# Output-projection drain and norm hand-off: squares of the last two pairs, high halves of the first two blocks, placement of one weight split

A Trainium2 kernel in raw Bass, reviewed for correctness before it was run.

## The reference

~~~python
import math
import jax
import jax.numpy as jnp
from jax import lax
import numpy as np
D_MODEL = 2048
BATCH = 1
SEQ = 512
DEPTH = 2
CHUNK = 64
N_MEM = 256
N_EVEN = (DEPTH + 1) // 2
N_ODD = DEPTH // 2
EPS = 1e-6
A_HEADS = 8
A_HEAD_DIM = 128
A_WIDTH = A_HEADS * A_HEAD_DIM
A_CONV = 4
B_HEADS = 8
B_QK_DIM = 64
B_QK_WIDTH = B_HEADS * 2 * B_QK_DIM
B_V_DIM = 2 * B_QK_DIM
B_WIDTH = B_HEADS * B_V_DIM
Q_BLOCK = 128
ROPE_THETA = 10000.0
C_WIDTH = D_MODEL
C_CONV = 3
M_HEADS = 4
M_HEAD_DIM = 128
M_WIDTH = M_HEADS * M_HEAD_DIM
AB_SIZES = (3 * A_WIDTH, A_WIDTH, A_HEADS, A_HEADS, B_QK_WIDTH, B_QK_WIDTH, B_WIDTH, B_WIDTH)
AB_IN = 4 * A_WIDTH + 2 * A_HEADS + 2 * B_QK_WIDTH + 2 * B_WIDTH
AB_OUT = A_WIDTH + B_WIDTH
kernel_name = 'hybrid_gdn_diffattn_shortconv_trunk'
def rms_norm(x, gain):
    xf = x.astype(jnp.float32)
    y = xf * lax.rsqrt(jnp.mean(xf * xf, axis=-1, keepdims=True) + EPS)
    return (y * gain.astype(jnp.float32)).astype(x.dtype)
def l2_normalize(x):
    xf = x.astype(jnp.float32)
    return (xf * lax.rsqrt(jnp.sum(xf * xf, axis=-1, keepdims=True) + EPS)).astype(x.dtype)
def split_sizes(t, sizes):
    return jnp.split(t, np.cumsum(sizes)[:-1].tolist(), axis=-1)
def causal_depthwise_conv(u, w):
    k = w.shape[0]
    return lax.conv_general_dilated(u, w[:, None, :].astype(u.dtype), window_strides=(1,),
                                    padding=[(k - 1, 0)], dimension_numbers=('NWC', 'WIO', 'NWC'),
                                    feature_group_count=u.shape[-1])
def rope_tables(seq, dim):
    inv_freq = ROPE_THETA ** (-jnp.arange(0, dim, 2, dtype=jnp.float32) / dim)
    ang = jnp.arange(seq, dtype=jnp.float32)[:, None] * inv_freq[None, :]
    return jnp.cos(ang), jnp.sin(ang)
def apply_rope(t, cos, sin):
    tf = t.astype(jnp.float32)
    t1, t2 = jnp.split(tf, 2, axis=-1)
    c = cos[None, :, None, None, :]
    s = sin[None, :, None, None, :]
    return jnp.concatenate([t1 * c - t2 * s, t2 * c + t1 * s], axis=-1).astype(t.dtype)
def lambda_init(layer):
    return 0.8 - 0.6 * math.exp(-0.3 * layer)
def gated_delta_rule(q, k, v, g, beta):
    bsz, seq, heads, dk = q.shape
    dv = v.shape[-1]
    n = seq // CHUNK
    f32 = jnp.float32
    def chunks(t):
        t = t.astype(f32).reshape((bsz, n, CHUNK, heads) + t.shape[3:])
        return jnp.moveaxis(t, 3, 1)
    q = chunks(q) * (dk ** -0.5)
    k = chunks(k)
    v = chunks(v)
    g = chunks(g)
    beta = chunks(beta)
    decay = jnp.cumsum(g, axis=-1)
    tril = jnp.tril(jnp.ones((CHUNK, CHUNK), dtype=bool))
    strict = jnp.tril(jnp.ones((CHUNK, CHUNK), dtype=bool), -1)
    diff = decay[..., :, None] - decay[..., None, :]
    gamma = jnp.where(tril, jnp.exp(jnp.where(tril, diff, 0.0)), 0.0)
    k_beta = k * beta[..., None]
    n_mat = jnp.where(strict, jnp.einsum('bhnid,bhnjd->bhnij', k_beta, k) * gamma, 0.0)
    eye = jnp.eye(CHUNK, dtype=f32)
    rhs = jnp.concatenate([v * beta[..., None], k_beta * jnp.exp(decay)[..., None]], axis=-1)
    sol = lax.linalg.triangular_solve(eye + n_mat, rhs, left_side=True, lower=True, unit_diagonal=True)
    u, w = sol[..., :dv], sol[..., dv:]
    qk = jnp.where(tril, jnp.einsum('bhnid,bhnjd->bhnij', q, k) * gamma, 0.0)
    q_dec = q * jnp.exp(decay)[..., None]
    k_dec = k * jnp.exp(decay[..., -1:] - decay)[..., None]
    chunk_decay = jnp.exp(decay[..., -1])
    def step(state, xs):
        qk_i, qd_i, kd_i, u_i, w_i, cd_i = xs
        v_new = u_i - jnp.einsum('bhcd,bhde->bhce', w_i, state)
        o = jnp.einsum('bhcd,bhde->bhce', qd_i, state) + jnp.einsum('bhij,bhje->bhie', qk_i, v_new)
        state = state * cd_i[..., None, None] + jnp.einsum('bhcd,bhce->bhde', kd_i, v_new)
        return state, o
    xs = tuple(jnp.moveaxis(t, 2, 0) for t in (qk, q_dec, k_dec, u, w, chunk_decay))
    state0 = jnp.zeros((bsz, heads, dk, dv), f32)
    _, o = lax.scan(step, state0, xs)
    return jnp.transpose(o, (1, 0, 3, 2, 4)).reshape(bsz, seq, heads, dv)
def differential_attention(q, k, v, lam):
    bsz, seq = q.shape[:2]
    nqb = seq // Q_BLOCK
    scale = B_QK_DIM ** -0.5
    qb = jnp.transpose(q.reshape(bsz, nqb, Q_BLOCK, B_HEADS, 2, B_QK_DIM), (1, 0, 3, 4, 2, 5))
    kt = jnp.transpose(k, (0, 2, 3, 1, 4))
    vt = jnp.transpose(v, (0, 2, 1, 3)).astype(jnp.float32)
    key_chunk = jnp.arange(seq) // CHUNK
    def one_block(args):
        blk, q_blk = args
        s = jnp.einsum('bhmqd,bhmkd->bhmqk', q_blk, kt, preferred_element_type=jnp.float32) * scale
        q_chunk = (blk * Q_BLOCK + jnp.arange(Q_BLOCK)) // CHUNK
        allowed = key_chunk[None, :] <= q_chunk[:, None]
        p = jax.nn.softmax(jnp.where(allowed, s, -jnp.inf), axis=-1)
        a = p[:, :, 0] - lam * p[:, :, 1]
        return jnp.einsum('bhqk,bhkd->bhqd', a, vt)
    o = lax.map(one_block, (jnp.arange(nqb), qb))
    return jnp.transpose(o, (1, 0, 3, 2, 4)).reshape(bsz, seq, B_HEADS, B_V_DIM)
def ab_mixer(h, w_in, conv_w, a_log, dt_bias, a_norm, lam_params, b_norm, w_out, lam_init, cos, sin):
    bsz, seq, _ = h.shape
    qkv_a, z_a, b_a, g_a, q_b, k_b, v_b, z_b = split_sizes(h @ w_in, AB_SIZES)
    qkv_a = jax.nn.silu(causal_depthwise_conv(qkv_a, conv_w))
    q_a, k_a, v_a = jnp.split(qkv_a, 3, axis=-1)
    a_heads = lambda t: t.reshape(bsz, seq, A_HEADS, A_HEAD_DIM)
    q_a = l2_normalize(a_heads(q_a))
    k_a = l2_normalize(a_heads(k_a))
    beta = jax.nn.sigmoid(b_a.astype(jnp.float32))
    log_decay = -jnp.exp(a_log.astype(jnp.float32)) * jax.nn.softplus(g_a.astype(jnp.float32) + dt_bias.astype(jnp.float32))
    o_a = gated_delta_rule(q_a, k_a, a_heads(v_a), log_decay, beta).astype(h.dtype)
    y_a = rms_norm(o_a, a_norm) * jax.nn.silu(a_heads(z_a))
    q_b = apply_rope(q_b.reshape(bsz, seq, B_HEADS, 2, B_QK_DIM), cos, sin)
    k_b = apply_rope(k_b.reshape(bsz, seq, B_HEADS, 2, B_QK_DIM), cos, sin)
    lp = lam_params.astype(jnp.float32)
    lam = jnp.exp(jnp.sum(lp[0] * lp[1])) - jnp.exp(jnp.sum(lp[2] * lp[3])) + lam_init
    o_b = differential_attention(q_b, k_b, v_b.reshape(bsz, seq, B_HEADS, B_V_DIM), lam).astype(h.dtype)
    y_b = rms_norm(o_b, b_norm) * (1.0 - lam_init) * jax.nn.silu(z_b.reshape(bsz, seq, B_HEADS, B_V_DIM))
    y = jnp.concatenate([y_a.reshape(bsz, seq, A_WIDTH), y_b.reshape(bsz, seq, B_WIDTH)], axis=-1)
    return y @ w_out
def conv_mixer(h, w_in, conv_w, w_out):
    u, b_gate, c_gate, z = jnp.split(h @ w_in, 4, axis=-1)
    y = b_gate * causal_depthwise_conv(c_gate * u, conv_w)
    return (y * jax.nn.silu(z)) @ w_out
def memory_cross_attention(h, mem_h, w_q, w_kv, w_o):
    bsz, seq, _ = h.shape
    n_mem = mem_h.shape[1]
    q, z = jnp.split(h @ w_q, 2, axis=-1)
    k, v = jnp.split(mem_h @ w_kv, 2, axis=-1)
    q = q.reshape(bsz, seq, M_HEADS, M_HEAD_DIM)
    k = k.reshape(bsz, n_mem, M_HEADS, M_HEAD_DIM)
    v = v.reshape(bsz, n_mem, M_HEADS, M_HEAD_DIM)
    s = jnp.einsum('bshd,bmhd->bhsm', q, k, preferred_element_type=jnp.float32) * (M_HEAD_DIM ** -0.5)
    p = jax.nn.softmax(s, axis=-1)
    o = jnp.einsum('bhsm,bmhd->bshd', p.astype(v.dtype), v).reshape(bsz, seq, M_WIDTH)
    return (o * jax.nn.silu(z)) @ w_o
def setup_inputs(seed: int = 0) -> dict:
    key = jax.random.key(seed)
    ks = jax.random.split(key, 22)
    f32 = jnp.float32
    def normal(k, shape, scale):
        return jax.random.normal(k, shape, f32) * scale
    def gain(k, shape):
        return 1.0 + normal(k, shape, 0.05)
    dt = jnp.exp(jax.random.uniform(ks[10], (N_EVEN, A_HEADS), f32, math.log(1e-3), math.log(1e-1)))
    return {
        'x': normal(ks[0], (BATCH, SEQ, D_MODEL), 1.0),
        'mem': normal(ks[1], (BATCH, N_MEM, D_MODEL), 1.0),
        'norm_pre': gain(ks[2], (DEPTH, D_MODEL)),
        'norm_post': gain(ks[3], (DEPTH, D_MODEL)),
        'xattn_norm_pre': gain(ks[4], (DEPTH, D_MODEL)),
        'xattn_norm_post': gain(ks[5], (DEPTH, D_MODEL)),
        'mem_norm': gain(ks[6], (DEPTH, D_MODEL)),
        'ab_w_in': normal(ks[7], (N_EVEN, D_MODEL, AB_IN), D_MODEL ** -0.5),
        'a_conv': normal(ks[8], (N_EVEN, A_CONV, 3 * A_WIDTH), A_CONV ** -0.5),
        'a_A_log': jnp.log(jax.random.uniform(ks[9], (N_EVEN, A_HEADS), f32, 1.0, 16.0)),
        'a_dt_bias': jnp.log(jnp.expm1(dt)),
        'a_out_norm': gain(ks[11], (N_EVEN, A_HEAD_DIM)),
        'b_lambda': normal(ks[12], (N_EVEN, 4, B_QK_DIM), 0.1),
        'b_out_norm': gain(ks[13], (N_EVEN, B_V_DIM)),
        'ab_w_out': normal(ks[14], (N_EVEN, AB_OUT, D_MODEL), AB_OUT ** -0.5),
        'c_w_in': normal(ks[15], (N_ODD, D_MODEL, 4 * C_WIDTH), D_MODEL ** -0.5),
        'c_conv': normal(ks[16], (N_ODD, C_CONV, C_WIDTH), C_CONV ** -0.5),
        'c_w_out': normal(ks[17], (N_ODD, C_WIDTH, D_MODEL), C_WIDTH ** -0.5),
        'm_w_q': normal(ks[18], (DEPTH, D_MODEL, 2 * M_WIDTH), D_MODEL ** -0.5),
        'm_w_kv': normal(ks[19], (DEPTH, D_MODEL, 2 * M_WIDTH), D_MODEL ** -0.5),
        'm_w_o': normal(ks[20], (DEPTH, M_WIDTH, D_MODEL), M_WIDTH ** -0.5),
    }
def reference(x, mem, norm_pre, norm_post, xattn_norm_pre, xattn_norm_post, mem_norm,
              ab_w_in, a_conv, a_A_log, a_dt_bias, a_out_norm, b_lambda, b_out_norm, ab_w_out,
              c_w_in, c_conv, c_w_out, m_w_q, m_w_kv, m_w_o):
    cos, sin = rope_tables(x.shape[1], B_QK_DIM)
    for layer in range(DEPTH):
        h = rms_norm(x, norm_pre[layer])
        if layer % 2 == 0:
            e = layer // 2
            y = ab_mixer(h, ab_w_in[e], a_conv[e], a_A_log[e], a_dt_bias[e], a_out_norm[e],
                         b_lambda[e], b_out_norm[e], ab_w_out[e], lambda_init(layer), cos, sin)
        else:
            o = layer // 2
            y = conv_mixer(h, c_w_in[o], c_conv[o], c_w_out[o])
        x = x + rms_norm(y, norm_post[layer])
        h = rms_norm(x, xattn_norm_pre[layer])
        m = rms_norm(mem, mem_norm[layer])
        y = memory_cross_attention(h, m, m_w_q[layer], m_w_kv[layer], m_w_o[layer])
        x = x + rms_norm(y, xattn_norm_post[layer])
    return x
_drawn_inputs = setup_inputs
def setup_inputs(seed=0):
    import zlib
    import numpy as np
    out = dict(_drawn_inputs(seed))
    spreads = {}
    factors = {}
    for name, (base, spread) in spreads.items():
        noise = np.random.default_rng([zlib.crc32(name.encode()), seed]).standard_normal(out[name].shape)
        drawn = base * np.exp(spread * noise) if base else spread * noise
        out[name] = jnp.asarray(drawn.astype(out[name].dtype))
    for name, factor in factors.items():
        out[name] = (out[name] * factor).astype(out[name].dtype)
    return out
~~~

## The kernel before

This version passed the check below.

Parts that the change does not touch are left out, as marked.

~~~python
import concourse.bass as bass
import concourse.mybir as mybir
import math
from contextlib import ExitStack
import numpy as np
F32, F32R = mybir.dt.float32, mybir.dt.float32r
ALU, ACT, AX = mybir.AluOpType, mybir.ActivationFunctionType, mybir.AxisListType
P = 128
T, D, MEM = 512, 2048, 256
KT = D // P
TT = T // P
EPS = 1e-6
HEADS, HD = 8, 128
QK = 64
MH = 4
CH = 64
LAM_INIT = 0.8 - 0.6 * math.exp(0.0)
AB_B = 4 * 1024 + 2 * HEADS
RAW_SLOTS, SPLIT_SLOTS = 4, 4
CW = 4 * 256
NEG = -1e30
BASE = 16
LEVELS = (16,)
AB_ITERS = 8
C_AB, P_AB = 0, 0
C_KV, P_KV = C_AB + 16 * AB_ITERS, P_AB + 4 * AB_ITERS
# ... lines 27 to 29 left out
C_C, P_C = C_O0 + 8, P_O0 + 8
# ... lines 31 to 33 left out
CHUNKS = C_O1 + 8
CONST = {}
# ... lines 36 to 40 left out
CONST_W = _at
RESIDENT_W = CONST["cos"][0]
PARAM = {}
# ... lines 44 to 49 left out
PARAM_W = _at
# ... lines 51 to 65 left out
D_HOPS = (["tr", "dk", "qb", "e1", "e2", "vb", "e5"] + [f"{x}{s}" for s in (4, 5) for x in ("p", "y")]
          + ["uw"] + [f"{x}{c}" for c in range(T // CH) for x in ("r", "s")] + ["ft"])
B_HOPS = ["vt"]
# ... lines 69 to 71 left out
C_HOPS = ["s0"] + [x for h in range(MH - 1) for x in (f"t{h}", f"s{h + 1}", f"o{h}")] + [f"t{MH - 1}", f"o{MH - 1}"]
# ... lines 73 to 83 left out
D_PLACES = {"tr": 2, "dk": 7, "qb": 4, "e1": 0, "e2": 4, "vb": 5, "e5": 5, "p": 1, "y4": 3, "y5": 2, "uw": 1, "r0": 2,
            "r": 1, "s0": 2, "s2": 2, "s4": 2, "s6": 2, "s": 1, "s7": 4}
B_REPLY = {"vt": 1.2, "a": 0.8, "a00": 2.0, "a10": 2.0, "b": 1.2, "b03": 1.8, "b13": 1.8, "f": 0.6}
D_SLOTS, B_SLOTS = placed(D_HOPS, 1, D_PLACES), weighted(B_HOPS, 18, 63, B_REPLY)
C_PLACES = {"s0": 5, "t": 0, "s": 2, "o": 2, "t3": 2}
C_SLOTS = placed(C_HOPS, 42, C_PLACES)
LAST_UNITS = ([(f, t) for f in (0, 1) for t in range(TT)] + [(f, t) for f in (2, 3) for t in (0, 1)]
              + [(f, t) for t in (2, 3) for f in (2, 3)])
MEM_TURNS = (2, 7, 8, 9, 10, 11, 12, 13)
TURN_Q, TURN_K = 3, 7
SPLIT_BEHIND = (9, 13)
AHEAD = 2
ACT_AHEAD, VECTOR_AHEAD = (1, 6, 7, 11, 12), (5, 8, 9, 13, 14)
# ... lines 97 to 103 left out
START_SPLITS = {(0, 0): 0, (0, 1): 1, (1, 1): 2, (1, 3): 3, (2, 1): 4, (2, 3): 5, (3, 1): 6, (3, 3): 7}
# ... lines 105 to 114 left out
def build(nc, books, dram):
    ctx = ExitStack()
    with ctx:
        sb = lambda name, width, dt=F32: ctx.enter_context(nc.sbuf_tensor(name, [P, width], dt))
        sem = lambda name: ctx.enter_context(nc.semaphore(name))
        steps = lambda name: Steps(sem(name), books.setdefault(name, {}))
        X = sb("residual", KT * T)
# ... lines 122 to 132 left out
        acc = [ctx.enter_context(nc.psum_tensor(f"acc{n}", [P, T], F32)) for n in range(4)]
        m01 = ctx.enter_context(nc.psum_tensor("m01", [P, 2, T], F32))
        m23 = ctx.enter_context(nc.psum_tensor("m23", [P, 2, T], F32))
        M = [m01[:, 0, :], m01[:, 1, :], m23[:, 0, :], m23[:, 1, :]]
# ... lines 137 to 219 left out
        SM, SA, SV, SG = steps("start_mm"), steps("start_act"), steps("start_vec"), steps("start_pool")
        EA, EV = steps("evac_act"), steps("evac_vec")
        GM, GA, GV, GG = steps("delta_mm"), steps("delta_act"), steps("delta_vec"), steps("delta_pool")
        BM, BA, BV, BG = steps("attn_mm"), steps("attn_act"), steps("attn_vec"), steps("attn_pool")
        MM, MA, MV, MG = steps("mem_mm"), steps("mem_act"), steps("mem_vec"), steps("mem_pool")
        OA, OG = steps("outproj_act"), steps("outproj_pool")
        ZA, ZV = steps("split_act"), steps("split_vec")
        NM, NA, NV, NG = steps("norm_mm"), steps("norm_act"), steps("norm_vec"), steps("norm_pool")
        CM, CA, CV = steps("cross_mm"), steps("cross_act"), steps("cross_vec")
        VA, VV = steps("conv_act"), steps("conv_vec")
        TA, TV = steps("z_act"), steps("z_vec")
        FM, FA, FV, FG = steps("final_mm"), steps("final_act"), steps("final_vec"), steps("final_pool")
        block = ctx.enter_context(nc.Block())
        LAYERS_Q, LAYERS_O, P_Q, P_O = (C_Q0, C_Q1), (C_O0, C_O1), (P_Q0, P_Q1), (P_O0, P_O1)
# ... lines 234 to 340 left out
        def _(act):
# ... lines 342 to 387 left out
            def delta(name, i):
# ... lines 389 to 410 left out
                elif name == "vb":
                    act.wait_ge(*GM("vb", i))
                    act.wait_ge(*GV("v_scale", i))
                    for h in range(2):
                        for t in range(TT):
                            n, o = h * TT + t, slice(h * T + t * P, h * T + (t + 1) * P)
                            act.activation(v_in[:, o], M[2 + h][:, t * P:(t + 1) * P], ACT.Copy,
                                           scale=v_scale[:, n:n + 1]).then_inc(*GA.did("v_in"))
                elif name == "dk":
                    act.wait_ge(*GV("gam", i))
                    act.activation(gam, gam, ACT.Exp).then_inc(*GA.did("gam"))
                elif name[0] == "p":
                    act.wait_ge(*GM(name, i))
                    if name == "p4":
                        act.wait_ge(*GV("t16", i))
                    act.activation(prod, flat(m01), ACT.Copy).then_inc(*GA.did(name))
                elif name == "uw":
                    act.wait_ge(*GM("uw", i))
                    act.activation(wq_w, halves(flat(m23)), ACT.Copy).then_inc(*GA.did("w"))
                    act.activation(u_tok, flat(m01), ACT.Copy).then_inc(*GA.did("u"))
                elif name[0] == "s":
                    c = int(name[1])
# ... lines 433 to 435 left out
                    act.activation(head2(o_tok[qs, :])[:, :, t * P:(t + 1) * P], head2(M[2 + c % 2][qs, 0:2 * HD]),
                                   ACT.Copy).then_inc(*GA.did(f"o{c}"))
                    if c % 2:
                        act.wait_ge(*GA.last())
# ... lines 440 to 443 left out
                elif name == "end":
                    act.wait_ge(*GV("end", i))
                    act.activation(coef, minus_half[:, 0:1], ACT.Copy).then_inc(*GA.did("end"))
            def attn(name, i):
                if name in ("begin", "begin_k"):
# ... lines 449 to 458 left out
                elif name == "vt":
                    act.wait_ge(*BM("vt", i))
                    act.activation(v_tok, flat(m01), ACT.Copy).then_inc(*BA.did("v"))
                elif name[0] == "a":
                    h, t = int(name[1]), int(name[2])
# ... lines 464 to 488 left out
            def tanh_conv(it, sec, n):
# ... lines 490 to 492 left out
                act.activation(tanh_t[:, n * T:(n + 1) * T], (qc, kc, vc)[sec][:, n * T:(n + 1) * T], ACT.Tanh,
                               scale=0.5).then_inc(*EA.did(f"t{sec}{n}"))
            def mem_squares(g):
                act.wait_ge(mem_in[g], 16)
                if g:
                    act.wait_ge(*MV(f"sum{g - 1}"))
                act.activation(tanh_t, mem_in_sb[:, 4 * g * MEM:4 * (g + 1) * MEM], ACT.Square)\
                    .then_inc(*MA.did(f"sq{g}"))
            def mem_high(l, g):
                if g == 0 or (l, g) == (0, 4):
                    act.wait_ge(chunk_used, C_KV if l else C_KV - 2 if g else C_KV - 3)
                for k in (2 * g, 2 * g + 1):
                    act.activation(mem_h(H_hi, l, k), mem_k(k), ACT.Copy, scale=pcol("mem_norm", l * KT + k))\
                        .then_inc(*MA.did(f"hi{l}{k}"))
            def ab_round(it, like):
                reply, i = (delta, it - 1) if like <= 4 else (attn, it - 5)
# ... lines 509 to 565 left out
            for it in range(4, AB_ITERS):
                ab_round(it, it)
            def split_input(r, src, c0, first=0, end=KT):
                if first == 0:
                    ZA.round(r)
                if end == KT:
                    split(c0 + 1)
                for k in range(first, end):
                    if k % 2 == 0:
                        if r == 1:
                            act.wait_ge(*VV("y1", k // 2))
                        elif k == KT - 2:
                            act.wait_ge(*BV("y1", 3))
                    act.wait_ge(chunk_used, c0 - 16 if r == 0 and k < 8 else c0 if r == 0 else c0 - 3 + k // 4)
                    act.activation(H_hi[:, k * T:(k + 1) * T], src(k), ACT.Copy).then_inc(*ZA.did(f"hi{k}"))
            def take_values(l):
                pair = P_KV + 3 * l + 2
                act.wait_ge(chunk_used, done_at(pair))
                act.wait_ge(acc_free, 2 * pair)
                act.wait_ge(*MG("pow"))
                act.wait_ge(*MV(f"lo1{4 * l + 11}"))
                for m in range(2):
                    act.activation(mv[:, (l * 2 + m) * MH * HD:(l * 2 + m + 1) * MH * HD], bank(pair, m), ACT.Copy,
                                   scale=t2[:, m:m + 1]).then_inc(acc_free, 1)
            for c in range(32):
                split(C_KV + c + AHEAD)
                if c % 16 >= 8 and c % 2 == 0:
                    split(C_KV + c + AHEAD + 1)
                if c == 16:
                    take_values(0)
                if c < 2:
                    mem_high(0, c + 6)
                if c in MEM_TURNS:
                    mem_high(1, MEM_TURNS.index(c))
                if c in (TURN_Q, TURN_K):
                    attn("begin_k" if c == TURN_K else "begin", 3)
                for name in hops_at(B_HOPS, B_SLOTS, 2 * c, 2 * c + 2):
                    attn(name, 3)
                if c >= 24:
                    split_input(0, xt, C_OUT0, c - 24, c - 23)
            take_values(1)
            def out_square(r, n, pair):
                for j in range(2):
                    final = (n, j) == (7, 1)
                    act.wait_ge(*((chunk_used, done_at(pair)) if final else (acc_free, 2 * pair + j + 1)))
                    if n:
                        act.wait_ge(*OG(f"a{2 * n + j - 2}", r))
                    act.activation(sqt[:, j * T:(j + 1) * T], bank(pair, j) if final else yt(2 * n + j), ACT.Square)\
                        .then_inc(*OA.did(f"s{2 * n + j}"))
            def out_phase(r, c0, p0, per):
                OA.round(r)
                for n in range(8):
                    for c in range(per):
                        split(c0 + per * n + c + 1)
                        if c == 0 and n:
                            out_square(r, n - 1, p0 + n - 1)
                for c in (1, 2):
                    split(c0 + 8 * per + c)
                out_square(r, 7, p0 + 7)
            def norm(r):
                NA.round(r)
                gain = ("x_pre", "norm_pre", "x_pre")[r]
                layer = (0, 1, 1)[r]
                for k in range(KT):
                    act.wait_ge(*(NG(f"x{k}", r) if k > 1 else NV(f"x{k}", r)))
                    if k > 1:
                        act.activation(H_hi[:, k * T:(k + 1) * T], xt(k), ACT.Copy, scale=pcol(gain, layer * KT + k))\
                            .then_inc(*NA.did(f"hi{k}"))
                    act.activation(yt(k), xt(k), ACT.Square).then_inc(*NA.did(f"sq{k}"))
                    split_ahead(split, ACT_AHEAD, k, (C_Q0, C_C, C_Q1)[r])
            def cross(l):
                CA.round(l)
                def gate(n):
                    for h in (2 * n, 2 * n + 1):
                        act.wait_ge(acc_free, 2 * (P_Q[l] + 2 + n) + h % 2 + 1)
                        act.activation(zt(h), cz[:, h * T:(h + 1) * T], ACT.Tanh, scale=0.5).then_inc(*CA.did(f"zt{h}"))
                def outputs(n):
                    act.wait_ge(chunk_used, LAYERS_Q[l] + 13)
                    for h in (2 * n, 2 * n + 1):
                        act.wait_ge(*CV(f"y{h}", l))
                        act.activation(H_hi[:, h * T:(h + 1) * T], cq[:, h * T:(h + 1) * T], ACT.Copy)\
                            .then_inc(*CA.did(f"hi{h}"))
                for c in range(16):
                    split(LAYERS_Q[l] + c + AHEAD)
                    for name in hops_at(C_HOPS, C_SLOTS, 4 * c, 4 * c + 4):
                        h = int(name[1])
                        if name[0] == "s":
                            act.wait_ge(*CV(f"nm{h}", l))
                            for t in range(TT):
                                act.activation(cp[:, t * MEM:(t + 1) * MEM], flat(m01)[:, t * MEM:(t + 1) * MEM],
                                               ACT.Exp, bias=nmx[:, t:t + 1], scale=q_scale[:, t:t + 1],
                                               accum_out=ssum[:, t:t + 1]).then_inc(*CA.did(f"p{h}"))
                        elif name[0] == "t":
                            act.wait_ge(*CM(name, l))
                            act.activation(cpt, flat(m23), ACT.Copy).then_inc(*CA.did(f"t{h}"))
                        else:
                            act.wait_ge(*CM(name, l))
# ... lines 663 to 699 left out
            def last_projection():
                for u, (f, t) in enumerate(LAST_UNITS):
# ... lines 702 to 710 left out
                    for k in (2 * u, 2 * u + 1) if u < 8 else ():
                        act.wait_ge(*FM(f"x{k}"))
                        act.activation(xt(k), M[k % 4], ACT.Copy).then_inc(*FA.did(f"x{k}"))
                act.wait_ge(*FG("pow3"))
                act.wait_ge(*FV("g33"))
                act.activation(token_y(3, 3), token_y(3, 3), ACT.Copy, scale=powed[:, 3:4]).then_inc(*FA.did("y33"))
            last_projection()
        @block.tensor
        def _(pe):
            def rows(out, col, n):
                for t in range(n):
                    last = pe.matmul(out(t), col(t).broadcast_to([P, P]), ident, start=True, stop=True)
                return last
            def chunk(g, pair, kt0, last_kt, width=T, hi=None, lo=None, ready=None, between=None, n=0):
                if isinstance(n, int):
                    g, pair, n = g + 16 * n, pair + 4 * n, 0
# ... lines 727 to 732 left out
                for k in range(4):
# ... lines 734 to 742 left out
                    if k == 3:
                        last.then_inc(chunk_used, 1)
                    if between is not None:
                        between(k)
# ... lines 747 to 778 left out
            def delta(name, i):
# ... lines 780 to 787 left out
                if name == "tr":
                    GM.round(i)
                    pe.wait_ge(*GA("sq", i))
                    if isinstance(i, int) and i == 0:
                        pe.wait_ge(*SA("decays"))
# ... lines 793 to 945 left out
            def value_chunks(g, pair, kt0, l, between):
# ... lines 947 to 951 left out
                for k in range(4):
                    kt = kt0 + k
                    for m in range(2):
# ... lines 955 to 959 left out
                        if (k, m) == (3, 1):
                            last.then_inc(chunk_used, 2)
                        between(2 * k + m)
            def mem_rms(c, k):
# ... lines 964 to 972 left out
            for c in range(32):
# ... lines 974 to 985 left out
                chunk(C_KV + c, P_KV + 3 * l + c % 16 // 4, 4 * (c % 4), KT - 1, width=MEM, between=between,
                      ready=(lambda kt: MV(f"lo{l}{kt}")) if c % 16 < 4 else None,
                      hi=lambda k: mem_h(H_hi, l, k), lo=lambda k: mem_h(H_lo, l, k))
            def ss_part(part, first, final):
                for t in range(TT):
                    last = pe.matmul(M[0][:, t:t + 1], part[:, t * P:(t + 1) * P], ones, start=first and t == 0,
                                     stop=final, skip_group_check=True)
                return last
            def last_chunk(g, pair, kt0, last_kt, r):
# ... lines 995 to 998 left out
                for j in range(2):
# ... lines 1000 to 1006 left out
                    if j == 0:
                        last.then_inc(*NM.did("last0"))
                    else:
                        last.then_inc(chunk_used, 1)
                    if j == int(last_kt < KT - 1):
                        pe.wait_ge(*OG("a13", r))
                        ss_part(acc_sq, True, False)
            def two_chunks(g, pair, ready):
                for half in range(2):
                    for n in range(2):
# ... lines 1017 to 1021 left out
                            pe.wait_ge(*ready(kt))
                            x = slice(kt * T, (kt + 1) * T)
                            for j in range(2):
                                o = s * CW + kt * 256 + j * P
                                pe.matmul(bank(pair + n, j), w_hi[:, o:o + P], H_hi[:, x], start=kt == 0, stop=False)
                                pe.matmul(bank(pair + n, j), w_hi[:, o:o + P], H_lo[:, x], start=False, stop=False)
                                last = pe.matmul(bank(pair + n, j), w_lo[:, o:o + P], H_hi[:, x], start=False, stop=kt == 3)
                        if half == 1:
                            last.then_inc(chunk_used, 1)
            def out_phase(r, c0, p0, per, ready):
                NM.round(r)
                if per == 1:
                    two_chunks(c0, p0, ready)
                for n in range(0 if per > 1 else 2, 8):
                    for c in range(per):
                        if n == 7 and c == per - 1:
                            last_chunk(c0 + per * n + c, p0 + n, 4 * c, 4 * per - 1, r)
                        else:
                            chunk(c0 + per * n + c, p0 + n, 4 * c, 4 * per - 1, ready=ready if n == 0 else None)
            def norm(r):
                pe.wait_ge(*OA("s14", r))
                ss_part(sqt[:, 0:T], False, False)
                pe.wait_ge(*OA("s15", r))
                ss_part(sqt[:, T:2 * T], False, True).then_inc(*NM.did("ss"))
                pe.wait_ge(*NG("pow", r))
                rows(lambda t: M[1][:, t * P:(t + 1) * P], lambda t: powed[:, t:t + 1], TT).then_inc(*NM.did("rows"))
            def opening(r, c0, p0):
                high = lambda kt: NA(f"hi{kt}", r) if kt > 1 else NV(f"hi{kt}", r)
                pe.wait_ge(acc_free, 2 * p0)
                for q in range(4):
                    pe.wait_ge(lo_ready, c0 + 2 * q + 2)
                    for k in range(4):
                        kt = 4 * q + k
                        x = slice(kt * T, (kt + 1) * T)
                        at_ = lambda n, j: ((c0 + 2 * q + n) % SPLIT_SLOTS) * CW + k * 256 + j * P
                        pe.wait_ge(*high(kt))
                        if kt == KT - 1:
                            pe.wait_ge(*NV(f"lo{kt}", r))
                            for n, j in ((0, 0), (0, 1), (1, 0), (1, 1)):
                                o = at_(n, j)
                                pe.matmul(bank(p0 + n, j), w_hi[:, o:o + P], H_hi[:, x], start=False, stop=False)
                                pe.matmul(bank(p0 + n, j), w_lo[:, o:o + P], H_hi[:, x], start=False, stop=False)
                                last = pe.matmul(bank(p0 + n, j), w_hi[:, o:o + P], H_lo[:, x], start=False, stop=True)
                                if j == 1:
                                    last.then_inc(chunk_used, 1)
                            continue
                        for n, j in ((0, 0), (0, 1), (1, 0), (1, 1)):
                            o = at_(n, j)
                            pe.matmul(bank(p0 + n, j), w_hi[:, o:o + P], H_hi[:, x], start=kt == 0, stop=False)
                            pe.matmul(bank(p0 + n, j), w_lo[:, o:o + P], H_hi[:, x], start=False, stop=False)
                        pe.wait_ge(*NV(f"lo{kt}", r))
                        for n, j in ((0, 0), (0, 1), (1, 0), (1, 1)):
                            o = at_(n, j)
                            last = pe.matmul(bank(p0 + n, j), w_hi[:, o:o + P], H_lo[:, x], start=False,
                                             stop=kt == KT - 1)
                            if k == 3 and j == 1:
                                last.then_inc(chunk_used, 1)
            def next_rms(r, c, k):
                if (c, k) == (9, 3):
                    pe.wait_ge(*NV("sum", r))
                    for t in range(TT):
                        last = pe.matmul(M[0][:, t:t + 1], acc_sq[:, t * P:(t + 1) * P], ones, start=True, stop=True)
                    last.then_inc(*NM.did("ss2"))
                if (c, k) == (10, 1):
                    pe.wait_ge(*NG("pow2", r))
                    rows(lambda t: M[1][:, t * P:(t + 1) * P], lambda t: powed[:, t:t + 1], TT)\
                        .then_inc(*NM.did("rows2"))
            def cross(l, r):
                CM.round(l)
                def hop(name):
                    h = int(name[1])
                    if name[0] == "s":
                        pe.wait_ge(acc_free, 2 * (P_Q[l] + h // 2) + h % 2 + 1)
                        if h == 0:
                            pe.wait_ge(*NV("rs", r))
                        for t in range(TT):
                            last = pe.matmul(flat(m01)[:, t * MEM:(t + 1) * MEM], cq[:, h * T + t * P:h * T + (t + 1) * P],
# ... lines 1099 to 1123 left out
            def last_projection():
# ... lines 1125 to 1145 left out
                def turned(k):
# ... lines 1147 to 1150 left out
                    for t in range(TT):
                        last = pe.transpose(M[k % 4][:, t * P:(t + 1) * P], xt(k)[:, t * P:(t + 1) * P], ident)
                        if t == 0 and k in (6, 14):
                            last.then_inc(chunk_used, 2)
                    last.then_inc(*FM.did(f"x{k}"))
                for u in range(3):
# ... lines 1157 to 1179 left out
        def _(dve):
            TTO, STT, TS = dve.tensor_tensor, dve.scalar_tensor_tensor, dve.tensor_scalar
# ... lines 1182 to 1193 left out
            def start_low(k):
                dve.wait_ge(*SA(f"hi{k}"))
                STT(out=H_lo[:, k * T:(k + 1) * T], in0=xt(k), scalar=pcol("norm_pre", k),
                    in1=H_hi[:, k * T:(k + 1) * T].bitcast(F32), op0=ALU.mult, op1=ALU.subtract)\
# ... lines 1198 to 1214 left out
            dve.wait_ge(*SM("ss"))
            TS(stat[:, 0:4], M[0][:, 0:4], 1.0 / D, EPS, ALU.mult, ALU.add).then_inc(*SV.did("stat"))
            split(C_AB + 9)
            dve.wait_ge(*SM("rows"))
# ... lines 1219 to 1380 left out
            def attn(name, i):
# ... lines 1382 to 1394 left out
                elif name[0] == "a" and name[2] != "4":
# ... lines 1396 to 1399 left out
                    then(dve.reduce_max(mx[:, 0:2], m01[:, :, 0:n], axis=AX.X))
                    TS(nmx[:, 0:2], mx[:, 0:2], -QK ** -0.5, None, ALU.mult).then_inc(*BV.did(f"nm{h}{t}"))
                    dve.wait_ge(*BA(f"p{h}{t}", i))
                    then(dve.reciprocal(rsum[:, 0:2], ssum[:, 0:2]))
# ... lines 1404 to 1407 left out
                elif name in ("b03", "b13"):
                    h = name[1]
                    dve.wait_ge(*BA("o" + h, i))
                    TS(stat[:, 0:4], stat[:, 0:4], 1.0 / HD, EPS, ALU.mult, ALU.add).then_inc(*BV.did("stat" + h))
                    dve.wait_ge(*BG("pow" + h, i))
                    TTO(tiles(o_sb), tiles(M[3]), over_row(powed[:, 0:4], TT, P), ALU.mult).then_inc(*BV.did("on" + h))
# ... lines 1414 to 1418 left out
            def convolve(it, sec, n, k):
# ... lines 1420 to 1422 left out
                if k == 0:
                    dve.wait_ge(chunk_used, ab_done(pair))
                    if n:
                        dve.wait_ge(*EV.last())
                    TTO(conv_in, bank(1 + sec, n), rs[:, :], ALU.mult).then_inc(acc_free, 1)
                    dve.wait_ge(acc_free, 2 * pair + n + 1)
                    TS(dst, conv_in, tap(3), None, ALU.mult).then_inc(*EV.did())
                else:
                    dve.wait_ge(*EV.last())
# ... lines 1432 to 1438 left out
            def keep(it, sec, n):
                pair = P_AB + 4 * it + 1 + sec
                dve.wait_ge(chunk_used, ab_done(pair))
                TTO((qc, kc, vc)[sec][:, n * T:(n + 1) * T], bank(1 + sec, n), rs[:, :], ALU.mult).then_inc(acc_free, 1)
            def take_z(it, like):
                if like == 0:
                    dve.wait_ge(*SA("sq15"))
                dve.wait_ge(chunk_used, 7 if like == 0 else ab_done(P_AB + 4 * it))
                for n in range(2):
                    TTO(xt(z_head(it, like, n)), bank(0, n), rs[:, :], ALU.mult).then_inc(acc_free, 1)
            def gate_z(it, like):
                TV.round(it)
# ... lines 1451 to 1463 left out
            def mem_add(g):
                dve.wait_ge(*MA(f"sq{g}"))
                dve.reduce_sum(mem_part if g else mem_sum, tanh_t.rearrange("p (k t) -> p t k", k=4), axis=AX.X)\
                    .then_inc(*MV.did(f"sum{g}" if g == 0 else None))
# ... lines 1468 to 1470 left out
            def mem_low(l, g):
                for k in (2 * g, 2 * g + 1):
                    dve.wait_ge(*MA(f"hi{l}{k}"))
                    STT(out=mem_h(H_lo, l, k), in0=mem_k(k), scalar=pcol("mem_norm", l * KT + k),
                        in1=mem_h(H_hi, l, k).bitcast(F32), op0=ALU.mult, op1=ALU.subtract).then_inc(*MV.did(f"lo{l}{k}"))
            def mem_rms(c):
                if c == 2:
                    dve.wait_ge(*MM("ss"))
                    TS(t1[:, 0:2], acc[2][:, 0:2], 1.0 / D, EPS, ALU.mult, ALU.add).then_inc(*MV.did("stat"))
                elif c == 3:
                    dve.wait_ge(*MM("rows"))
# ... lines 1482 to 1544 left out
            def take_keys(q):
                l, j = q // 4, q % 4
                pair = P_KV + 3 * l + j
                dve.wait_ge(*MV(f"lo1{4 * l + 2 * j + 1}"))
                dve.wait_ge(chunk_used, done_at(pair))
                dve.wait_ge(acc_free, 2 * pair)
                for n in range(2):
                    TTO(mkt(l, 2 * j + n), bank(pair, n, MEM), rs[:, 0:MEM], ALU.mult).then_inc(acc_free, 1)
            def split_input(r, src, c0, first=0, end=KT):
                if first == 0:
                    ZV.round(r)
                if end == KT:
                    split(c0 + 1)
                for k in range(first, end):
                    dve.wait_ge(*ZA(f"hi{k}", r))
                    TTO(H_lo[:, k * T:(k + 1) * T], src(k), H_hi[:, k * T:(k + 1) * T].bitcast(F32), ALU.subtract)\
                        .then_inc(*ZV.did(f"lo{k}"))
            for c in range(32):
                if c in (2, 3):
                    mem_rms(c)
                split(C_KV + c + AHEAD)
                if c % 16 >= 8 and c % 2 == 0:
                    split(C_KV + c + AHEAD + 1)
                if c == 0:
                    for n in range(2):
                        keep(7, 2, n)
                if c < 2:
                    mem_low(0, c + 6)
                if c in MEM_TURNS:
                    mem_low(1, MEM_TURNS.index(c))
                if c in (TURN_Q, TURN_K):
                    attn("begin_k" if c == TURN_K else "begin", 3)
                if c in (4, 8, 20, 24):
                    take_keys(c // 4 - 1)
                for name in hops_at(B_HOPS, B_SLOTS, 2 * c, 2 * c + 2):
                    attn(name, 3)
                if c >= 24:
                    split_input(0, xt, C_OUT0, c - 24, c - 23)
            def out_phase(r, c0, p0, per):
                def take(n):
                    if n < 7:
                        dve.wait_ge(chunk_used, done_at(p0 + n))
                    for j in range(2):
                        if n == 7:
                            dve.wait_ge(*(OA("s15", r) if j else NM("last0", r)))
                        dve.tensor_copy(yt(2 * n + j), bank(p0 + n, j)).then_inc(acc_free, 1)
                for n in range(8):
                    for c in range(per):
                        split(c0 + per * n + c + 1)
                        if c == 0 and n:
                            take(n - 1)
                for c in (1, 2):
                    split(c0 + 8 * per + c)
                take(7)
            def norm(r):
                NV.round(r)
                dve.wait_ge(*NM("ss", r))
                TS(stat[:, 0:4], M[0][:, 0:4], 1.0 / D, EPS, ALU.mult, ALU.add).then_inc(*NV.did("stat"))
                dve.wait_ge(*NM("rows", r))
                post = ("norm_post", "x_post", "norm_post", "x_post")[r]
                pre = ("x_pre", "norm_pre", "x_pre", None)[r]
                layer, next_layer = r // 2, (0, 1, 1, 1)[r]
                def scaled(k):
                    STT(out=yt(k), in0=yt(k), scalar=pcol(post, layer * KT + k), in1=M[1], op0=ALU.mult, op1=ALU.mult)\
                        .then_inc(*NV.did(f"y{k}"))
                def whole(k):
                    dve.wait_ge(*NV(f"y{k}", r))
                    TTO(xt(k), xt(k), yt(k), ALU.add).then_inc(*NV.did(f"x{k}"))
                    dve.wait_ge(*NV.last())
                    TS(H_hi[:, k * T:(k + 1) * T], xt(k), pcol(pre, next_layer * KT + k), None, ALU.mult)\
                        .then_inc(*NV.did(f"hi{k}"))
                    low(k)
                def low(k):
                    dve.wait_ge(*(NA(f"hi{k}", r) if k > 1 else NV.last()))
                    STT(out=H_lo[:, k * T:(k + 1) * T], in0=xt(k), scalar=pcol(pre, next_layer * KT + k),
                        in1=H_hi[:, k * T:(k + 1) * T].bitcast(F32), op0=ALU.mult, op1=ALU.subtract)\
                        .then_inc(*NV.did(f"lo{k}"))
                dve.wait_ge(acc_free, 2 * (P_OUT0 + 8, P_O0 + 8, P_OUT1 + 8, P_O1 + 8)[r])
                scaled(0)
                whole(0)
                scaled(1)
                scaled(2)
                whole(1)
                for k in range(3, KT + 2):
                    if k < KT:
                        scaled(k)
                    if k == 3 or k > 4:
                        low(k - 1 if k == 3 else k - 2)
                    split_ahead(split, VECTOR_AHEAD, k, (C_Q0, C_C, C_Q1)[r])
                dve.wait_ge(*NA("sq15", r))
            def sum_squares(r, c):
                for w in {7: (8,), 8: (4, 2, 1)}.get(c, ()):
                    if w < 8:
                        dve.wait_ge(*NV.last())
                    TTO(Y[:, 0:w * T] if w > 1 else acc_sq, Y[:, 0:w * T], Y[:, w * T:2 * w * T], ALU.add)\
                        .then_inc(*NV.did("sum"))
                if c == 9:
                    dve.wait_ge(*NM("ss2", r))
                    TS(stat[:, 0:4], M[0][:, 0:4], 1.0 / D, EPS, ALU.mult, ALU.add).then_inc(*NV.did("stat2"))
            def next_rows(r):
                dve.wait_ge(*NM("rows2", r))
                dve.tensor_copy(rs[:, :], M[1]).then_inc(*NV.did("rs"))
                dve.wait_ge(*NV.last())
            def cross(l, r):
                CV.round(l)
                def then(ins, tag=None):
                    ins.then_inc(*CV.did(tag))
                    dve.wait_ge(*CV.last())
                def take(n):
                    dve.wait_ge(chunk_used, LAYERS_Q[l] + opening_done(n))
                    for j in range(2):
                        dst = (cq, cz)[n // 2][:, (2 * (n % 2) + j) * T:(2 * (n % 2) + j + 1) * T]
# ... lines 1657 to 1666 left out
                def outputs(n):
# ... lines 1668 to 1673 left out
                    for h in (2 * n, 2 * n + 1):
                        o = slice(h * T, (h + 1) * T)
                        dve.wait_ge(*CA(f"hi{h}", l))
                        TTO(H_lo[:, o], cq[:, o], H_hi[:, o].bitcast(F32), ALU.subtract).then_inc(*CV.did(f"lo{h}"))
                def reply(name):
                    h = int(name[1])
# ... lines 1680 to 1714 left out
            def last_projection():
                def gained(f, t, u):
                    dve.wait_ge(*FA(f"s{f}{t}"))
                    TTO(token_y(f, t), acc[u % 4][:, :], gain(f), ALU.mult).then_inc(*FV.did(f"g{f}{t}"))
                def root(t):
                    dve.wait_ge(*FA(f"s2{t}"))
                    dve.reduce_sum(stat[:, 4 + t:5 + t], square_sums[:, 4 * t:4 * t + 3], axis=AX.X).then_inc(*FV.did())
                    dve.wait_ge(*FV.last())
                    TS(stat[:, 4 + t:5 + t], stat[:, 4 + t:5 + t], 1.0 / D, EPS, ALU.mult, ALU.add).then_inc(*FV.did())
                    dve.wait_ge(*FV.last())
                    dve.wait_ge(*FA(f"s3{t}"))
# ... lines 1726 to 1751 left out
            def take_conv(n, j, first=False):
                dve.wait_ge(chunk_used, C_C + (opening_done(j) if first else 4 * (j + 1)) + 16 * n)
                if j == 1:
                    dve.wait_ge(acc_free, 2 * (P_C + 1) + 8 * n)
# ... lines 1756 to 1766 left out
            def use_conv(n, j):
                dve.wait_ge(acc_free, 2 * (P_C + j + 1) + 8 * n)
                for k in range(2):
                    o = slice(k * T, (k + 1) * T)
                    tap = lambda d: pcol("c_conv", (2 * n + k) * 3 + d)
                    if j == 1:
                        TTO(cu[:, o], cu[:, o], rs_sq, ALU.mult).then_inc(*VV.did())
                        dve.wait_ge(*VV.last())
                        TS(cv[:, o], cu[:, o], tap(2), None, ALU.mult).then_inc(*VV.did())
                        for d in (1, 2):
                            dve.wait_ge(*VV.last())
# ... lines 1778 to 1910 left out
def shape_constants():
# ... lines 1912 to 1928 left out
    put("cos", np.tile(np.cos(angle), (4, 1)))
    put("sin", np.concatenate([-np.sin(angle), np.sin(angle)] * 2, axis=0))
    return c
def kernel(x, mem, norm_pre, norm_post, xattn_norm_pre, xattn_norm_post, mem_norm, ab_w_in, a_conv, a_A_log,
# ... lines 1933 to 1952 left out
    for final in (False, True):
        nc = bacc.Bacc("TRN2", target_bir_lowering=False, num_devices=1, dynamic_dma_scratch_size=128)
        dram = {n: nc.dram_tensor("in_" + n, a.shape, F32, kind="ExternalInput").ap() for n, a in arrays.items()}
        dram["out"] = nc.dram_tensor("out", (T, D), F32, kind="ExternalOutput").ap()
        dram["blocks"] = nc.dram_tensor("diagonal_blocks", (64, BASE * BASE), F32, kind="Internal").ap()
        dram["decays"] = nc.dram_tensor("decay_rows", (4 * HEADS, P), F32, kind="Internal").ap()
        dram["inverses"] = nc.dram_tensor("block_inverses", (BASE, 64 * BASE), F32, kind="Internal").ap()
# ... lines 1960 to 1963 left out
~~~

## The change

The change shortens the critical path from the end of each output projection into the following norm and the next projection's opening. ScalarE squares the last two pairs straight from their PSUM banks rather than waiting for VectorE's copies, and VectorE copies afterwards. ScalarE also produces the high halves of blocks 0 and 1, as it already does for all the others. VectorE delays one weight split until it would otherwise idle waiting for the broadcast rows.

~~~diff
--- before.py
+++ after.py
@@ -605,10 +605,11 @@
                     split_input(0, xt, C_OUT0, c - 24, c - 23)
             take_values(1)
             def out_square(r, n, pair):
                 for j in range(2):
-                    final = (n, j) == (7, 1)
-                    act.wait_ge(*((chunk_used, done_at(pair)) if final else (acc_free, 2 * pair + j + 1)))
+                    final = n >= 6
+                    act.wait_ge(*(NM("last0", r) if (n, j) == (7, 0) else (chunk_used, done_at(pair)) if final else
+                                  (acc_free, 2 * pair + j + 1)))
                     if n:
                         act.wait_ge(*OG(f"a{2 * n + j - 2}", r))
                     act.activation(sqt[:, j * T:(j + 1) * T], bank(pair, j) if final else yt(2 * n + j), ACT.Square)\
                         .then_inc(*OA.did(f"s{2 * n + j}"))
@@ -627,12 +628,12 @@
                 gain = ("x_pre", "norm_pre", "x_pre")[r]
                 layer = (0, 1, 1)[r]
                 for k in range(KT):
                     act.wait_ge(*(NG(f"x{k}", r) if k > 1 else NV(f"x{k}", r)))
-                    if k > 1:
-                        act.activation(H_hi[:, k * T:(k + 1) * T], xt(k), ACT.Copy, scale=pcol(gain, layer * KT + k))\
-                            .then_inc(*NA.did(f"hi{k}"))
-                    act.activation(yt(k), xt(k), ACT.Square).then_inc(*NA.did(f"sq{k}"))
+                    act.activation(H_hi[:, k * T:(k + 1) * T], xt(k), ACT.Copy, scale=pcol(gain, layer * KT + k))\
+                        .then_inc(*NA.did(f"hi{k}"))
+                    for sq in ((), (0, 1))[k] if k < 2 else (k,):
+                        act.activation(yt(sq), xt(sq), ACT.Square).then_inc(*NA.did(f"sq{sq}"))
                     split_ahead(split, ACT_AHEAD, k, (C_Q0, C_C, C_Q1)[r])
             def cross(l):
                 CA.round(l)
                 def gate(n):
@@ -1045,9 +1046,9 @@
                 ss_part(sqt[:, T:2 * T], False, True).then_inc(*NM.did("ss"))
                 pe.wait_ge(*NG("pow", r))
                 rows(lambda t: M[1][:, t * P:(t + 1) * P], lambda t: powed[:, t:t + 1], TT).then_inc(*NM.did("rows"))
             def opening(r, c0, p0):
-                high = lambda kt: NA(f"hi{kt}", r) if kt > 1 else NV(f"hi{kt}", r)
+                high = lambda kt: NA(f"hi{kt}", r)
                 pe.wait_ge(acc_free, 2 * p0)
                 for q in range(4):
                     pe.wait_ge(lo_ready, c0 + 2 * q + 2)
                     for k in range(4):
@@ -1581,26 +1582,26 @@
                 if c >= 24:
                     split_input(0, xt, C_OUT0, c - 24, c - 23)
             def out_phase(r, c0, p0, per):
                 def take(n):
-                    if n < 7:
+                    if n < 6:
                         dve.wait_ge(chunk_used, done_at(p0 + n))
                     for j in range(2):
-                        if n == 7:
-                            dve.wait_ge(*(OA("s15", r) if j else NM("last0", r)))
+                        if n >= 6:
+                            dve.wait_ge(*OA(f"s{2 * n + j}", r))
                         dve.tensor_copy(yt(2 * n + j), bank(p0 + n, j)).then_inc(acc_free, 1)
                 for n in range(8):
                     for c in range(per):
                         split(c0 + per * n + c + 1)
                         if c == 0 and n:
                             take(n - 1)
-                for c in (1, 2):
-                    split(c0 + 8 * per + c)
+                split(c0 + 8 * per + 1)
                 take(7)
             def norm(r):
                 NV.round(r)
                 dve.wait_ge(*NM("ss", r))
                 TS(stat[:, 0:4], M[0][:, 0:4], 1.0 / D, EPS, ALU.mult, ALU.add).then_inc(*NV.did("stat"))
+                split((C_Q0, C_C, C_Q1)[r] + 2)
                 dve.wait_ge(*NM("rows", r))
                 post = ("norm_post", "x_post", "norm_post", "x_post")[r]
                 pre = ("x_pre", "norm_pre", "x_pre", None)[r]
                 layer, next_layer = r // 2, (0, 1, 1, 1)[r]
@@ -1609,23 +1610,21 @@
                         .then_inc(*NV.did(f"y{k}"))
                 def whole(k):
                     dve.wait_ge(*NV(f"y{k}", r))
                     TTO(xt(k), xt(k), yt(k), ALU.add).then_inc(*NV.did(f"x{k}"))
-                    dve.wait_ge(*NV.last())
-                    TS(H_hi[:, k * T:(k + 1) * T], xt(k), pcol(pre, next_layer * KT + k), None, ALU.mult)\
-                        .then_inc(*NV.did(f"hi{k}"))
-                    low(k)
                 def low(k):
-                    dve.wait_ge(*(NA(f"hi{k}", r) if k > 1 else NV.last()))
+                    dve.wait_ge(*NA(f"hi{k}", r))
                     STT(out=H_lo[:, k * T:(k + 1) * T], in0=xt(k), scalar=pcol(pre, next_layer * KT + k),
                         in1=H_hi[:, k * T:(k + 1) * T].bitcast(F32), op0=ALU.mult, op1=ALU.subtract)\
                         .then_inc(*NV.did(f"lo{k}"))
                 dve.wait_ge(acc_free, 2 * (P_OUT0 + 8, P_O0 + 8, P_OUT1 + 8, P_O1 + 8)[r])
                 scaled(0)
                 whole(0)
                 scaled(1)
+                whole(1)
+                low(0)
                 scaled(2)
-                whole(1)
+                low(1)
                 for k in range(3, KT + 2):
                     if k < KT:
                         scaled(k)
                     if k == 3 or k > 4:
~~~

## The check

The check is the build for the chip, then a run in the instruction-level simulator with its race detector on. The run must end, and the outputs must be finite and agree with the reference within bounds. The ways it can end:

A. it passes
B. a data race: two accesses to the same memory (SBUF, PSUM or DRAM) that nothing orders, a PSUM bank conflict among them
C. a semaphore race: a wait that different increments can meet, or an increment or clear that is not ordered with a wait and can change what the wait sees
D. deadlock or hang: instructions wait on each other for ever, whether the build finds the cycle, the simulator stops, or the run times out
E. NaN or inf turns up in an output or on the way
F. wrong values: finite, but they differ from the reference by more than the check allows
G. a read of memory that was never written or still holds another tile's data, or an access out of bounds
H. the build refuses the kernel: no space, an operand or instruction that the hardware rules do not allow, or a check of the builder such as low-precision accumulation
I. the chip stops the program with an error

## The review, before the run

**PSUM banks of pairs 6 and 7 (most reordered).**
- PE writes `bank(p0+n, j)`, ScalarE squares it, and VectorE then copies it.
- For n = 6, ScalarE waits `(chunk_used, done_at(pair))`, the same bound VectorE's `take` used before.
- For (7, 0) it waits `NM("last0", r)`, raised once the j = 0 half is finished. PE may still be writing j = 1, but the four `acc` tensors are [128, 512] fp32, one bank each, so the halves lie in different banks.
- For (7, 1) it waits `done_at(p0+7)`, as before.
- VectorE waits `OA(f"s{2 * n + j}", r)` before each copy, so two engines never read one bank together. While VectorE copies j = 0, ScalarE reads j = 1.
- `acc_free` rises only after that copy, so it now covers ScalarE's read too. `opening` waits `acc_free >= 2 * p0` before writing those banks again.
- `acc_free` still gets two increments per pair, 16 per phase, all from VectorE.

**Cycles among the engines.**
- With per = 4, `last_chunk` makes PE wait `OG("a13")` between its two halves. a13 needs s13, which needs pair 6 finished on PE plus a11. Pair 6 is finished by then, so there is no loop.
- s14 needs last0 and a12. s15 needs a13 and the final `chunk_used`. Neither needs VectorE's copies of pair 7.
- s11 needs VectorE's `take(5)`, which comes before `take(6)`.
- With per = 1 the a13 wait follows the `chunk_used` increment, and the same order holds.

**`sqt` and `acc_sq`.** Each half of `sqt` is rewritten only after `OG(f"a{2 * n + j - 2}")`, as before. PE reads s14 and s15 after their OA waits.

**Moved weight split.**
- `c0 + 8 * per + 2` equals `(C_Q0, C_C, C_Q1)[r] + 2` for r = 0, 1, 2, taking four chunks per pair in the wide projections and one in the narrow ones.
- VectorE's order stays +1, +2, then the `VECTOR_AHEAD` splits.
- PE needs `lo_ready >= c0 + 2` for the opening's first quarter and `c0 + 4` for its second. Chunk +2 is therefore not needed before `NM("ss")`, behind which it now sits.
- ScalarE still makes its half of +2 in `out_phase`.
- Index 3 is not a new problem, because the loop in the same `norm` already indexes that triple by r.

**High halves of blocks 0 and 1.**
- ScalarE waits `NV("x0")` or `NV("x1")`, then writes `H_hi`. VectorE's `low` waits `NA(f"hi{k}", r)`, and `opening` now uses NA for every block.
- VectorE's order is x0, y1, x1, `low(0)`, y2, `low(1)`. ScalarE's hi1 needs x1, which is issued before `low(0)` can block, so there is no deadlock.
- `low` reads `xt(k)` written by VectorE itself; the chain x → ScalarE → NA orders that.
- Old PE reads of `H_hi` precede `NM("ss")` and `NM("rows")`, which precede x0.
- The gain columns agree: x_pre/0, norm_pre/1, x_pre/1 on both engines.

**Squares over Y.** The loop gives k = 0 nothing, k = 1 blocks 0 and 1, and later k itself: 16 in all. `yt(0)` and `yt(1)` are overwritten after x0 and x1, so VectorE's adds have read them. `sq15` is still last, so the final wait covers all.

**Semaphore counts.** The Steps books are filled over two build passes, so the dropped NV tags and added NA tags renumber themselves. NM, NA, OA and `chunk_used` each have one incrementing engine here.

**Numerics.** The squares see the same fp32 data in PSUM as in Y. The high half uses the same ScalarE copy with scale as the other 14 blocks, and the low half subtracts what was actually stored.

**Least trust.** The weight `split` helpers and the pool's norm code are among the lines left out. A leftover `NV("hi0")` wait, or a ScalarE split ahead of s14 or s15 that depends on VectorE's low half of +2, would break this. Nothing visible suggests either: the visible reader, `opening`, was changed, and the split order is kept.

A 0.88, B 0.04, C 0.01, D 0.04, E 0.005, F 0.01, G 0.005, H 0.01, I 0.00

Forecast: A

## The result

The version passed the check.

## An earlier try

An earlier version of this change failed with a data race:

~~~text
PsumBankConflict: PSUM bank conflict (core 0): Activation READ(acc0) and the earlier DVE READ(acc0) both use PSUM bank 0, partitions 0-31, and nothing orders them: the earlier instruction is DVE instruction #1043 and engine Activation is only synchronized with DVE instructions through #1040. Two engines may not access one 2048-byte PSUM bank within the same 32-partition quadrant at the same time, reads included and whether or not their bytes overlap (here partitions 0-127 on DVE and 0-127 on Activation): the bank is one single-ported RAM per partition and the hardware does not arbitrate. On trn2 the NEFF runs to completion and NRT reports TRAINIUM_NC_ERROR_TYPE_PSUM_COLLISION (NRT_EXEC_COMPLETED_WITH_ERR, code 1004), a colliding read can return corrupted data and a colliding Activation or DVE write is mostly dropped; measured for every pairing of a PE write, an Activation read or write and a DVE read or write in one block, clean across quadrants and across banks. Order the two with a semaphore wait, or put them on different banks. (neuron-cc's scheduler fences such pairs, in a pass concourse does not run; Tile serializes the accesses to each PSUM bank.)
[cut]
~~~

From that version to this one:

~~~diff
--- before.py
+++ after.py
@@ -1577,23 +1577,23 @@
                     attn("begin_k" if c == TURN_K else "begin", 3)
                 if c in (4, 8, 20, 24):
                     take_keys(c // 4 - 1)
                 for name in hops_at(B_HOPS, B_SLOTS, 2 * c, 2 * c + 2):
                     attn(name, 3)
                 if c >= 24:
                     split_input(0, xt, C_OUT0, c - 24, c - 23)
             def out_phase(r, c0, p0, per):
                 def take(n):
-                    if n < 7:
+                    if n < 6:
                         dve.wait_ge(chunk_used, done_at(p0 + n))
                     for j in range(2):
-                        if n == 7:
-                            dve.wait_ge(*(OA("s15", r) if j else NM("last0", r)))
+                        if n >= 6:
+                            dve.wait_ge(*OA(f"s{2 * n + j}", r))
                         dve.tensor_copy(yt(2 * n + j), bank(p0 + n, j)).then_inc(acc_free, 1)
                 for n in range(8):
                     for c in range(per):
                         split(c0 + per * n + c + 1)
                         if c == 0 and n:
                             take(n - 1)
                 split(c0 + 8 * per + 1)
                 take(7)
             def norm(r):
~~~

## Which parts matter

Each of these was run through the same check:

- the change without its part at lines 609 to 610 (from `final = (n, j) == (7, 1)`) of the kernel before: deadlocked ("DeadlockException: Deadlock detected! / simulate(): machine quiescent with 50 timeline(s) still parked — deadlock: /   core 0 I-13751: parked on SemWait { wait: SyncWait { sync_type: semaphore, id: 160, ant_name: Some("outproj_act"), wait_mode: sem_ge_imm, wait_value: Some(13), wait_reg: None }, receive_overhead_ns: 7 }")
- the change without its part at lines 631 to 634 (from `if k > 1:`) of the kernel before: failed with a data race ("RaceCondition: Single-core race (core 0) / READ(residual) without proper synchronization with prior op WRITE(residual) which is DVE instruction #1056, but this READ is only synchronized with DVE instructions through #1055. / Prior Instruction I-13771 : DVE TensorTensor wait:S[norm_vec]>=4 out=[dt.float32@residual_set+512:[[8192, 128], [1, 512]]] in=[dt.float32@residual_set+512:[[8192, 128], [1, 512]], dt.float32@work_set+512:[[17024, 128], [1, 512]]] op=AluOpType.add  update:S[norm_vec]++1")
- the change without its part at lines 1613 to 1627 (from `dve.wait_ge(*NV.last())`) of the kernel before: failed with a data race ("RaceCondition: Single-core race (core 0) / WRITE(input_hi) without proper synchronization with prior op WRITE(input_hi) which is DVE instruction #1055, but this WRITE is only synchronized with DVE instructions through #1054. / Prior Instruction I-13776 : DVE TensorScalarPtr wait:S[norm_vec]>=3 out=[dt.float32r@input_hi_set:[[8192, 128], [1, 512]]] in=[dt.float32@residual_set:[[8192, 128], [1, 512]], dt.float32@parameters_set+64:[[322, 128], [1, 1]]] op0=AluOpType.mult reverse0=False op1=AluOpType.bypass reverse1=False apply_transpose=False is_tensor_scal")

## Why

**The last two pairs' banks.** In the old code, ScalarE squared every half but the last from `yt`, after `acc_free` showed that VectorE had copied it. The changed `out_square` reads `bank(pair, j)` for both halves of pairs 6 and 7. VectorE copies the same banks, so the two reads must be ordered, although neither writes. PSUM Partial Sum Buffer, a page of the Trainium skill, counts reads by two engines in one bank and quadrant as a collision.

The order comes from `dve.wait_ge(*OA(f"s{2 * n + j}", r))` under `if n >= 6`. ScalarE's square raises that tag on completion, so the square comes first and the copy second, half by half.

The earlier try decides this point. It differs from the passing version, in the diff shown, only in `take`. There VectorE waited only for PE at pair 6 and for `NM("last0", r)` at the first half of pair 7. ScalarE waited for PE too, so nothing ordered the two readers of those three halves. The detector reported an Activation read of acc0 against an earlier DVE read of acc0. The report does not name the pair, and `bank` is left out.

**The two sides must change together.** The run without the part at lines 609 to 610 deadlocked on outproj_act at 13. In a round that starts at zero, s12 is the thirteenth square.
- On VectorE, `take(6)` places the wait for s12 before the copy that raises `acc_free`.
- On ScalarE, the old line places the wait for `acc_free` at 2 * pair + 1 before the square that raises s12.

Each wait stands ahead of the increment the other needs. The new ScalarE line waits for PE instead, which breaks the cycle. The printed text does not name the parked engine, so its identity is inferred.

**PE's side of the banks.** ScalarE waits `done_at` for pair 6, `NM("last0", r)` for half (7, 0) and `done_at` for (7, 1). `acc_free` still rises only after VectorE's copy, which now follows the square. The `acc_free` wait in `opening` therefore covers both readers.

**High halves of blocks 0 and 1.** Nothing here would order two engines that both write them. The run without the part at lines 1613 to 1627 kept VectorE's `TS(H_hi...)` while ScalarE wrote the same block after x0. The detector reported two writes of input_hi. The earlier one was DVE #1055, and the later one was synchronised only through #1054.

**x1 before `low(1)`.** VectorE writes `xt(1)` and later reads it in `low(1)`. The old `dve.wait_ge(*NV.last())` after each x is gone. The order now runs through another engine: ScalarE waits for x1, writes hi1 and raises its NA tag, and `low(1)` waits `NA(f"hi{k}", r)`.

The run without the part at lines 631 to 634 removed ScalarE's hi0 and hi1. A read of residual then raced with DVE #1056, the add that writes block 1, since its reader was synchronised only through #1055. The numbers fit: stat, y0, x0 and y1 raise norm_vec to 4, which is the value #1056 waits for. The reader is not named. `low(1)` fits, because it reads block 1 and VectorE's last wait before it on its own work is for y1. `low(0)` stays ordered by that y1 wait.

**Squares over Y.** Blocks 0 and 1 are squared at k = 1, after the waits for x0 and x1. Both adds have then finished reading `yt(0)` and `yt(1)`.

**Not settled.** The moved split, the edit of `opening` and the delayed squares were not run separately. `Steps`, `split`, `bank` and the pool's code are left out. How `Steps` resolves a tag that nothing raises is not shown.

## On a chip

The pass shows that the accesses are ordered and the values within the check's bounds in the simulator; whether the shorter hand-off saves time on a chip rests on nothing shown. The PSUM page of the Trainium skill says a read-against-read collision on one bank and quadrant returns wrong data and status 1004, and the code orders those reads by increments on the reading instructions themselves.

## The review in hindsight

The forecast was right. The deciding step was "VectorE waits `OA(f"s{2 * n + j}", r)` before each copy, so two engines never read one bank together." The earlier try, which lacked that wait on three of the four halves, failed at exactly this kind of access.

The statement "the chain x → ScalarE → NA orders that" also named the support whose removal gave the residual race.

The least trusted places were not the ones the runs tested. The review named left-out helpers and the pool's norm code. The runs bear on visible hand-offs instead, among them the read order on the shared banks, and `low(1)` left with no VectorE wait of its own on x1. The review named the support of each, but not that it was the sole one. It checked that s14 and s15 do not need VectorE's copies of pair 7, but did not describe the cycle that arises if only VectorE's side of the bank hand-off is switched.

## What to carry to other kernels

When an engine starts reading a PSUM bank directly instead of another engine's copy, order it against the other reader as well as the writer: two reads of one bank already conflict. Reverse both waits of such a hand-off together, since the earlier try with one side changed raced and the run with the other side changed deadlocked. When work moves to another engine, remove the old writer. Then check which same-engine read-after-write now depends on the new engine's semaphore.
